# A change to a kernel

A Trainium2 kernel in Tile for eight cores. Each change is traced through the code before it is run; then its result is given, and at the end why.

## The inputs

From the reference program:

~~~python
D_MODEL = 1024
BATCH = 1
SEQ = 256
DEPTH = 1
DEC_BATCH = 1
DEC_SEQ = 1024
PAST_LEN = 128
N_ATTN_HEADS = 8
N_KV_HEADS = 2
ATTN_HEAD_DIM = 64
WINDOW = 128
ATTN_BLOCK = 128
ROPE_THETA = 10000.0
N_GLA_HEADS = 4
GLA_KEY_DIM = 64
GLA_VALUE_DIM = 128
GLA_GATE_RANK = 16
GLA_GATE_NORMALIZER = 16.0
GLA_CHUNK = 64
D_FF = 2816
EPS = 1e-6
ATTN_Q = N_ATTN_HEADS * ATTN_HEAD_DIM
ATTN_KV = N_KV_HEADS * ATTN_HEAD_DIM
GLA_QK = N_GLA_HEADS * GLA_KEY_DIM
GLA_V = N_GLA_HEADS * GLA_VALUE_DIM
MIX_WIDTH = ATTN_Q + GLA_V
IN_SPLIT_OFFSETS = [ATTN_Q, ATTN_Q + ATTN_KV, ATTN_Q + 2 * ATTN_KV, ATTN_Q + 2 * ATTN_KV + GLA_QK, ATTN_Q + 2 * ATTN_KV + 2 * GLA_QK, ATTN_Q + 2 * ATTN_KV + 2 * GLA_QK + GLA_V, ATTN_Q + 2 * ATTN_KV + 2 * GLA_QK + 2 * GLA_V, ATTN_Q + 2 * ATTN_KV + 2 * GLA_QK + 2 * GLA_V + GLA_GATE_RANK]
IN_PROJ_WIDTH = ATTN_Q + 2 * ATTN_KV + 2 * GLA_QK + 2 * GLA_V + 2 * GLA_GATE_RANK
kernel_name = 'hymba_swa_gla_macaron_encoder'
def setup_float32(seed: int = 0) -> dict:
    key = jax.random.key(0)
    ks = jax.random.split(key, 24)
    f32 = jnp.float32
    def w(k, shape, fan_in):
        return jax.random.normal(k, shape, f32) * (fan_in ** -0.5)
    def gain(k, shape):
        return 1.0 + 0.01 * jax.random.normal(k, shape, f32)
    return {
        'x_prompt': jax.random.normal(ks[0], (BATCH, SEQ, D_MODEL), f32),
        'x_sample': jax.random.normal(ks[1], (DEC_BATCH, DEC_SEQ, D_MODEL), f32),
        'norm_ffn1': gain(ks[2], (DEPTH, D_MODEL)),
        'w_ffn1_gate': w(ks[3], (DEPTH, D_MODEL, D_FF), D_MODEL),
        'w_ffn1_up': w(ks[4], (DEPTH, D_MODEL, D_FF), D_MODEL),
        'w_ffn1_down': w(ks[5], (DEPTH, D_FF, D_MODEL), D_FF),
        'norm_mix': gain(ks[6], (DEPTH, D_MODEL)),
        'w_in': w(ks[7], (DEPTH, D_MODEL, IN_PROJ_WIDTH), D_MODEL),
        'attn_sink': 0.5 * jax.random.normal(ks[8], (DEPTH, N_ATTN_HEADS), f32),
        'w_gla_decay_fwd': w(ks[9], (DEPTH, GLA_GATE_RANK, GLA_QK), GLA_GATE_RANK),
        'b_gla_decay_fwd': 0.1 * jax.random.normal(ks[10], (DEPTH, GLA_QK), f32),
        'w_gla_decay_bwd': w(ks[11], (DEPTH, GLA_GATE_RANK, GLA_QK), GLA_GATE_RANK),
        'b_gla_decay_bwd': 0.1 * jax.random.normal(ks[12], (DEPTH, GLA_QK), f32),
        'gla_out_norm': gain(ks[13], (DEPTH, GLA_VALUE_DIM)),
        'w_out': w(ks[14], (DEPTH, MIX_WIDTH, D_MODEL), MIX_WIDTH),
        'norm_ffn2': gain(ks[15], (DEPTH, D_MODEL)),
        'w_ffn2_gate': w(ks[16], (DEPTH, D_MODEL, D_FF), D_MODEL),
        'w_ffn2_up': w(ks[17], (DEPTH, D_MODEL, D_FF), D_MODEL),
        'w_ffn2_down': w(ks[18], (DEPTH, D_FF, D_MODEL), D_FF),
        'norm_final': gain(ks[19], (D_MODEL,)),
    }
def setup_float32(seed=0):
    import zlib
    import numpy as np
    out = dict(_drawn_inputs(seed))
    spreads = {}
    factors = {'norm_ffn1': 8.0,
     'norm_mix': 6.739,
     'attn_sink': 8.0,
     'b_gla_decay_fwd': 4.622,
     'b_gla_decay_bwd': 4.784,
     'gla_out_norm': 8.0,
     'norm_ffn2': 8.0,
     'norm_final': 5.676}
    for name, (base, spread) in spreads.items():
        noise = np.random.default_rng([zlib.crc32(name.encode()), seed]).standard_normal(out[name].shape)
        drawn = base * np.exp(spread * noise) if base else spread * noise
        out[name] = __import__('jax').numpy.asarray(drawn.astype(out[name].dtype))
    for name, factor in factors.items():
        out[name] = (out[name] * factor).astype(out[name].dtype)
    return out
def setup_inputs():
    return {k: jnp.asarray(v).astype(jnp.bfloat16) for k, v in setup_float32(0).items()}
~~~

## The kernel

This version passes the check below. Parts that the changes do not touch are left out, as marked.

~~~python
from contextlib import ExitStack
import numpy as np
import ml_dtypes
from concourse import bass, mybir
from concourse.libnrt import (
    PhysicalAddress,
    get_dma_mask_from_physical,
    logical_to_physical_core_id,
)
BF = mybir.dt.bfloat16
F32 = mybir.dt.float32
I32 = mybir.dt.int32
AF = mybir.ActivationFunctionType
OP = mybir.AluOpType
PE = mybir.EngineType.PE
ACT = mybir.EngineType.Activation
SP = mybir.EngineType.SP
POOL = mybir.EngineType.Pool
NT = 320
ARMS = 128
EPS = 1e-6
SUBS = ((128, 192), (0, 128))
BLK = ((0, 128), (128, 128), (256, 64))
def input_shard_spec():
    tok = (None, ("core_a", "core_b"), None)
    return {
        "x_prompt": tok,
        "x_sample": tok,
# ... lines 29 to 40 left out
def _tables():
# ... lines 42 to 93 left out
    t["idf"] = np.eye(128, dtype=np.float32)
    return t
NWARM = 24
def kernel(tc, ins, outs):
    nc = tc.nc
    V, S, G, T, D = nc.vector, nc.scalar, nc.gpsimd, nc.tensor, nc.sync
    tabs = {k: nc.inline_tensor(a, name="tab_" + k) for k, a in _tables().items()}
    pid = D.partition_id()
    par = pid % 2
    def arm_peer(arm, lg):
        pp = logical_to_physical_core_id(lg, arm.node_id_4, trn_type="TRN2")
        pa = PhysicalAddress.from_phys(pp)
        mask = get_dma_mask_from_physical(arm.pa.phys, pp)
        return dict(pid=pa.pnc, routing_id=pa.rid, dma_engine_mask=mask)
    def incs(arm, src, dst):
        a = logical_to_physical_core_id(src, arm.node_id_4, trn_type="TRN2")
        b = logical_to_physical_core_id(dst, arm.node_id_4, trn_type="TRN2")
        return bin(get_dma_mask_from_physical(a, b)).count("1")
    with ExitStack() as es:
        sb = es.enter_context(tc.sbuf_pool(name="sb", bufs=1))
        wk = es.enter_context(tc.sbuf_pool(name="wk", bufs=2))
        pg = es.enter_context(tc.psum_pool(name="pg", bufs=2))
        pb = es.enter_context(tc.psum_pool(name="pb", bufs=4))
        def bank(name, dt=F32):
            return pb.tile([128, 512 if dt == F32 else 1024], dt, name=name, tag="b")
        def dbank(name):
            return pg.tile([128, 2, 512], F32, name=name, tag="gu")
        ph = [0]
        placed = []
        tags = {}
        def st(shape, dt, name, tag=None, til=None):
            a, b = ph[0], ph[0] if til is None else til
            size = int(np.prod(shape[1:])) * (4 if dt == F32 else 2)
            size = -(-size // 32) * 32
            if tag in tags:
                off = tags[tag]
            else:
                off = 0
                for o, e in sorted((o, e) for o, e, x, y in placed if x <= b and a <= y):
                    if off + size <= o:
                        break
                    off = max(off, e)
                if tag:
                    tags[tag] = off
            placed.append((off, off + size, a, b))
            return sb.tile(shape, dt, name=name, tag=name, offset=off)
        def wt(shape, dt, name, tag):
            return wk.tile(shape, dt, name=name, tag=tag)
        last_mm = [None]
        def keep(t, n):
            for i in range(n):
                T.matmul(t[:, 1, 320:512], lhsT=ones[:], rhs=xm[:, i % 8, 0:192], start=True, stop=True)
        def mm(out, lhsT, rhs, start, stop):
            last_mm[0] = T.matmul(out, lhsT=lhsT, rhs=rhs, start=start, stop=stop)
        def bc(ap, n):
            return ap.unsqueeze(1).to_broadcast([ap.shape[0], n, ap.shape[1]])
        r1 = st([128, 8, NT], BF, "r1", til=9)
        r2 = [st([128, 4, 192], BF, "r2_0", til=9), st([128, 4, 192], BF, "r2_1", til=9), st([128, 8, 128], BF, "r2_2", til=9)]
        r3 = [st([128, 4, 192], BF, f"r3_{i}", til=9) for i in range(2)]
        YP = ((0, 512), (512, 384), (896, 128))
        r3e = [st([128, w], BF, f"r3e_{i}", til=9) for i, (_, w) in enumerate(YP)]
        rk = st([128, 3, NT], BF, "rk", til=9)
        rdc = st([128, 3, 4], F32, "rdc", til=9)
        gr = st([128, 3, 256], BF, "gr", til=9)
        rvt = st([128, 3, 192], BF, "rvt", til=9)
        rv = [rvt[:, j] for j in range(3)]
        fb0 = [st([128, 4, 512], BF, f"fb0{i}", til=9) for i in range(2)]
        fb = [None, st([128, 4, 1024], BF, "fb1", til=9), st([128, 2, 1024], BF, "fb2", til=9)]
        shared = [r1, rk, rdc, gr, rvt, *r2, *r3, *r3e, *fb0, *fb[1:]]
        cc = es.enter_context(
            tc.collective(replica_groups=[list(range(8))], shared_outs=[t[:] for t in shared], sems=24)
        )
        sems = list(cc.sems)
        def pair_sends(pairs):
            js = [(sems.pop(), dst, src) for dst, src in pairs]
            for arm in tc.SwitchCoreId([POOL], n=ARMS):
                peer = dict(
                    pid=arm.pa.pnc ^ 1,
                    routing_id=arm.pa.rid,
                    dma_engine_mask=get_dma_mask_from_physical(arm.pa.phys, arm.pa.phys ^ 1),
                )
                for sem, dst, src in js:
                    cc.remote_dma(dst, src, remote_sem=sem, **peer)
            return [lambda sem=sem, dst=dst: cc.wait_inc(sem, 16, acquire=[dst]) for sem, dst, src in js]
        def pair_send(dst, src):
            return pair_sends([(dst, src)])[0]
        es.enter_context(tc.manual_schedule(engines={PE, ACT, SP, POOL}))
        xs = [st([128, 1024], BF, f"xs{b}") for b in range(2)]
        xp = st([64, 1024], BF, "xp")
        cst = st([128, 1280], BF, "cst", til=9)
        idt = st([128, 128], BF, "idt", til=9)
        ident = idt[:]
        grow1 = st([8, 128], BF, "grow1")
        grow = st([25, 128], BF, "grow")
        def rows8(nm):
            return ins[nm][:].flatten().rearrange("(a b) -> a b", b=128)
        ones = st([128, 128], BF, "ones", til=9)
        V.memset(ones[:], 1.0)
        D.dma_start(out=xs[0][:], in_=ins["x_sample"][0, 0:128, :])
        S.dma_start(out=idt[:], in_=tabs["cst"][:, 0:128])
        G.dma_start(out=grow1[:], in_=rows8("norm_ffn1"))
        D.dma_start(out=xp[:], in_=ins["x_prompt"][0, :, :])
        S.dma_start(out=xs[1][:], in_=ins["x_sample"][0, 128:256, :])
        S.preload_act_table_set("natural_log_exp_and_others")
        FC = ((0, 2), (2, 4), (4, 6), (6, 8), (8, 10), (10, 11))
        def make_gu(i, til):
# ... lines 200 to 209 left out
            def gate(k, f):
                c = [j for j, (a, b) in enumerate(FC) if a <= f < b][0]
                o = (f - FC[c][0]) * 128
                return wg[c][:, k, o : o + 128], wu[c][:, k, o : o + 128]
            return gate, loads
        def make_d(i, til):
            wd = [st([128, 1024], BF, f"w{i}d{k}", til=til) for k in range(11)]
            loads = [(wd[k][:], ins[f"w_ffn{i}_down"][0, k * 128 : k * 128 + 128, :]) for k in range(11)]
            return wd, loads
        gate1, lg1 = make_gu(1, 9)
        wd1, ld1 = make_d(1, 2)
# ... lines 221 to 241 left out
        WK, WKS, WV, WGQ, WGK, WQ, WGG = 32, 160, 288, 608, 736, 864, 1120
# ... lines 243 to 277 left out
        def pump(n):
            for o, i in late[:n]:
                d = D.dma_start(out=o, in_=i)
                tc.add_manual_dep(
                    d.ins,
                    last_mm[0].ins.name,
                    mybir.DependencyInfo(mybir.DependencyClass.Sync, mybir.DependencyReason.DATA),
                    reason="paced weight load",
                )
            del late[:n]
# ... lines 288 to 292 left out
        xq = st([128, 8, NT], BF, "xq", til=1)
        warm = dbank("warm")
        def warmup(n):
            for i in range(n):
                T.matmul(warm[:, i % 2, 0:128], lhsT=ones[:], rhs=ones[:], start=True, stop=True)
        warmup(NWARM)
        tps = [bank("tp", BF) for mi in range(4)]
        tvs = [tp[:, 0 : 2 * NT].rearrange("p (a t) -> p a t", a=2) for tp in tps]
        gps = dbank("gps")
        for src, o, n in ((xs[0], 0, 128), (xp, 256, 64), (xs[1], 128, 128)):
            for m in range(8):
                T.transpose(tvs[m // 2][:, m % 2, o : o + n], src[:, 128 * m : 128 * m + 128], ident[0:n, 0:n])
            if o == 256:
                mm(gps[:, 0, 0:8], grow1[:], ident[0:8, 0:8], True, True)
                V.tensor_copy(out=gain1[:], in_=gps[:, 0, 0:8])
        warmup(6)
        for mi in range(4):
# ... lines 310 to 315 left out
            if mi:
                S.activation(xq[:, m - 1 : m + 1, :], tvs[mi][:], AF.Square)
        for mi in range(4):
            m = 2 * mi
# ... lines 320 to 322 left out
        def rstat(ss, n, name, scale):
            ln = wt([128, NT], F32, "ln", "t1")
            S.activation(ln[:, 0:n], ss, AF.Ln, bias=eps[:], scale=scale)
            r = st([128, n], F32, name, til=ph[0] + (ph[0] == 3))
            S.activation(r[:], ln[:, 0:n], AF.Exp, scale=-0.5)
            return r
        ph[0] = 1
        h1 = st([128, 11, NT], BF, "h1", til=2)
        def gu1(gu, f, w):
            for k in range(8):
                mm(gu[:, w, 0:NT], gate1(k, f)[w], xg[:, k, :], k == 0, k == 7)
        def act1(gu, f):
            tmp = wt([128, 2, NT], BF, "gutmp", "t1")
            V.tensor_tensor(out=tmp[:], in0=gu[:, :, 0:NT], in1=bc(R1[:], 2), op=OP.mult)
            sl = wt([128, NT], BF, "slt", "t2")
            S.activation(sl[:], tmp[:, 0, :], AF.Silu)
            V.tensor_tensor(out=h1[:, f, :], in0=tmp[:, 1, :], in1=sl[:], op=OP.mult)
        g01 = [dbank("gu"), dbank("gu")]
        gu1(g01[0], 0, 0)
        gu1(g01[1], 1, 0)
        ss = bank("ss")
        for k in (0, 1, 2, 3, 4, 5, 6, 7):
            mm(ss[:, 0:NT], ones[:], xq[:, k, :], k == 0, k == 7)
        R1 = rstat(ss[:, 0:NT], NT, "R1", 1.0 / 1024)
        S.preload_act_table_set("silu_and_others")
# ... lines 348 to 351 left out
        for f in range(2, 11):
            gu = dbank("gu")
            gu1(gu, f, 0)
            gu1(gu, f, 1)
            act1(gu, f)
        S.preload_act_table_set("natural_log_exp_and_others")
        ph[0] = 2
# ... lines 359 to 364 left out
        def down1(dn, m, ks):
            for k in ks:
                mm(dn[:, 0:NT], wd1[k][:, 128 * m : 128 * m + 128], h1[:, k, :], k == 0, k == 10)
                if m in (2, 4) and k == 4:
                    pump(2)
        def down1_out(dn, m):
            S.activation(s1[:, m, :], dn[:, 0:NT], AF.Copy, scale=0.5)
            V.scalar_tensor_tensor(
                out=x1[:, m, :], in0=dn[:, 0:NT], scalar=0.5, in1=xT[:, m, :], op0=OP.mult, op1=OP.add
            )
        def recv1(a, b):
            for m in range(a, b):
                V.tensor_tensor(out=x1[:, m, :], in0=x1[:, m, :], in1=r1[:, m, :], op=OP.add)
                if m not in XA:
                    V.tensor_scalar(out=xm[:, m, :], in0=x1[:, m, :], scalar1=gmix[:, m : m + 1], scalar2=None, op0=OP.mult)
        XA = ()
        def sq1(a, b):
            for m in range(a, b):
                if m in XA:
                    S.activation(xm[:, m, :], x1[:, m, :], AF.Copy, scale=gmix[:, m : m + 1])
                S.activation(xmq[:, m, :], x1[:, m, :], AF.Square)
        PIECES = ((0, 2), (2, 4), (4, 6), (6, 7), (7, 8))
        dns = [bank("dn"), bank("dn")]
        for m in range(2):
            down1(dns[m], m, range(10))
# ... lines 390 to 392 left out
        waits = [pair_send(r1[:, 0:2, :], s1[:, 0:2, :])]
        gpb = bank("gpb")
        for pi, (a, b) in enumerate(PIECES[1:], 1):
            for m in range(a, b):
                dn = bank("dn")
                down1(dn, m, range(11))
                down1_out(dn, m)
                if m == 2:
                    mm(gpb[:, 0:25], grow[:], ident[0:25, 0:25], True, True)
                    V.tensor_copy(out=gains[:], in_=gpb[:, 0:25])
            waits.append(pair_send(r1[:, a:b, :], s1[:, a:b, :]))
# ... lines 404 to 420 left out
        ORD = ((2, 1, 0), (0, 1, 2))
        C = st([128, 4, 3], F32, "C")
        diag = st([128, 4, 3, 128], BF, "diag")
        for c in range(4):
            j = ORD[c // 2][0]
            x = 3 * (c // 2) + j
            G.tensor_scalar(out=diag[:, c, j, :], in0=ident, scalar1=gm[:, x : x + 1], scalar2=None, op0=OP.mult)
        pr, ss = bank("pr"), bank("ss2")
        dk = dbank("dk")
        for k in range(8):
            mm(pr[:, 0:NT], win[:, k, 0:128], xm[:, k, :], k == 0, k == 7)
            for j, w in ((0, WK), (1, WKS)):
                mm(dk[:, j, 0:NT], win[:, k, w : w + 128], xm[:, k, :], k == 0, k == 7)
            mm(ss[:, 0:NT], ones[:], xmq[:, k, :], k == 0, k == 7)
        R = rstat(ss[:, 0:NT], NT, "Rm", 1.0 / 1024)
        V.tensor_tensor(out=rT[0:32, :], in0=pr[0:32, 0:NT], in1=R[0:32, :], op=OP.mult)
# ... lines 437 to 442 left out
        def ring(dst, src, half=False):
            sem = sems.pop()
            for arm in tc.SwitchCoreId([POOL], n=ARMS):
                lg = arm.logical
                base, r = lg - lg % 8, lg % 8
                g, p = r // 2, r % 2
                for j in range(3):
                    to = (g + 3 - j) % 4
                    part = (src[:, 0:256] if to > g else src[:, 256:512]) if half else src[:]
                    cc.remote_dma(dst[:, j, :], part, remote_sem=sem, **arm_peer(arm, base + 2 * to + p))
                tot = sum(incs(arm, base + 2 * ((g + j) % 4) + p, lg) for j in (1, 2, 3))
                cc.wait_inc(sem, tot, acquire=[dst[:]])
        ring(rk, kr)
        pump(1)
        nm = st([128, 10], F32, "nm", til=5)
        den = st([128, 10], F32, "den", til=5)
# ... lines 459 to 461 left out
        def kpiece(b, j):
            i = b - 1 + j
            if i < 0:
                return rk[:, 2, 128:256], rv[2][:, 64:128]
            if i > 1:
                return rk[:, 0, 0:128], rv[0][:, 0:64]
            return kr[:, 128 * i : 128 * i + 128], va[:, i, :]
        JO = (0, 2, 1)
        def scores(b, hs):
            us_ = []
            for h in hs:
                e64 = slice(64 * (h % 2), 64 * (h % 2) + 64)
                sp = bank("sp")
                mm(sp[:, 0:256], ident, amask[:, 256 * b : 256 * b + 256], True, False)
                mm(sp[:, 384:385], ident, sinkb[:, h : h + 1], False, False)
                order = [1, 2, 0] if b == 0 else [0, 1, 2]
                for x, j in enumerate(order):
                    mm(
                        sp[:, 128 * JO[j] : 128 * JO[j] + 128], qr[e64, h // 2, 128 * b : 128 * b + 128], kpiece(b, j)[0][e64, :],
                        False, x == 2,
                    )
                us_.append((4 * b + h, sp))
            return us_
        def pscores():
            us_ = []
            for hp in range(2):
                sp = bank("sp")
                mm(sp[:, 64:256], ident, amask[:, 512:704], True, False)
                mm(sp[:, 256:257], ident, sinkb[:, 8 + hp : 9 + hp], False, False)
                for e in range(2):
                    e64 = slice(64 * e, 64 * e + 64)
                    for s in range(4):
                        rhs = kr[e64, 256:320] if s == 0 else rk[e64, s - 1, 256:320]
                        mm(sp[e64, 64 * s : 64 * s + 64], qr[e64, hp, 256:320], rhs, False, s == 3)
                us_.append((8 + hp, sp))
            return us_
        def smax(units, w):
            for u, sp in units:
                V.tensor_reduce(out=nm[:, u : u + 1], in_=sp[:, 0 : w + 1], axis=mybir.AxisListType.X, op=OP.max, negate=True)
        def sexp(units, w):
            ps = []
            for u, sp in units:
                p_ = st([128, 386], BF, f"p_{u}", tag=f"p_{u % 4}{u // 8}", til=5)
                S.activation(p_[:, 0 : w + 1], sp[:, 0 : w + 1], AF.Exp, bias=nm[:, u : u + 1], accum_out=den[:, u : u + 1])
                ps.append((u, p_))
            return ps
        def snorm(ps, eng=V):
            u0, u1 = ps[0][0], ps[-1][0] + 1
            V.reciprocal(rden[:, u0:u1], den[:, u0:u1])
            out = []
            for u, p_ in ps:
                rd = st([128, 128], BF, f"rd_{u}", tag=f"rd_{u % 4}{u // 8}", til=5)
                eng.tensor_scalar(out=rd[:], in0=ident, scalar1=rden[:, u : u + 1], scalar2=None, op0=OP.mult)
                out.append((p_, rd))
            return out
        def probs(b, hs, ps):
            pts = []
            for h, (p_, rd) in zip(hs, ps):
                tp = bank("ptp")
                for j in range(3):
                    mm(tp[:, 128 * j : 128 * j + 128], p_[:, 128 * JO[j] : 128 * JO[j] + 128], rd[:], True, True)
                pt = st([128, 384], BF, f"pt{b}{h}", tag=f"pt{h}", til=5)
                if b == 0 and h % 2:
                    S.copy(out=pt[:], in_=tp[:, 0:384])
                else:
                    V.tensor_copy(out=pt[:], in_=tp[:, 0:384])
                pts.append(pt)
            return pts
        def attend(b, pts, out):
            for h in range(4):
                e, hp = h % 2, h // 2
                for j in range(3):
                    mm(out[64 * e : 64 * e + 64, hp, :], kpiece(b, j)[1], pts[h][:, 128 * j : 128 * j + 128], j == 0, j == 2)
            (V.tensor_copy if b else S.copy)(out=oma[:, :, 128 * b : 128 * b + 128], in_=out)
        def pprobs(ps):
            pts = []
            for hp in range(2):
                p_, rd = ps[hp]
                tp = bank("ptp")
                for s in range(4):
                    mm(tp[0:64, 128 * s : 128 * s + 128], p_[:, 64 * s : 64 * s + 64], rd[:], True, True)
                pt = st([64, 512], BF, f"ptq{hp}")
                if hp == 0:
# ... lines 545 to 547 left out
                pts.append(pt)
            return pts
        def pattend(pts):
            for hp in range(2):
                for e in range(2):
                    for s in range(4):
                        vv = va[0:64, 2, :] if s == 0 else rv[s - 1][0:64, 128:192]
                        mm(
                            oT[64 * e : 64 * e + 64, hp, 256:320], vv, pts[hp][:, 128 * s + 64 * e : 128 * s + 64 * e + 64], s == 0, s == 3
                        )
            V.tensor_copy(out=oma[:, :, 256:320], in_=oT[:, :, 256:320])
        dq = dbank("dq")
        def qproj(j):
            for k in range(8):
                mm(dq[:, j, 0:NT], win[:, k, WQ + 128 * j : WQ + 128 * j + 128], xm[:, k, :], k == 0, k == 7)
        qproj(0)
        pump(1)
        sn = bank("sn")
        for i, (o, n) in enumerate(BLK):
            mm(sn[0:n, i : i + 1], R[0:1, o : o + n], one[0:1, 0:1], True, True)
        z01, z2 = bank("z01"), bank("z2")
        for i, (o, n) in enumerate(BLK):
            dst = z01[:, 256 * i : 256 * i + 256] if i < 2 else z2[0:64, 0:256]
            mm(dst, rT[:, o : o + n], wdec[:], True, True)
        qproj(1)
        pump(1)
        la = st([128, 3, 256], BF, "la")
        zz = ((z01, 0, 128, 512), (z2, 2, 64, 256))
# ... lines 576 to 592 left out
        V.tensor_copy(out=rn[0:64, 2:3], in_=sn[0:64, 2:3])
        dg = dbank("dg")
        for j, w in ((0, WGQ), (1, WGK)):
            for k in range(8):
                mm(dg[:, j, 0:NT], win[:, k, w : w + 128], xm[:, k, :], k == 0, k == 7)
            pump(1)
            if j == 0:
                qp = dbank("qp")
                for jj in range(2):
                    mm(qp[:, jj, 0:NT], cst[:, 128:256], qraw[:, jj, :], True, True)
        qs = wt([128, 2, NT], BF, "qs", "t1")
        V.tensor_tensor(out=qs[:], in0=qp[:, :, 0:NT], in1=bc(csR[:, 1, :], 2), op=OP.mult)
# ... lines 605 to 608 left out
        def vblock(i):
            o, n = BLK[i]
            dvi = bank("dvi")
            for k in range(8):
                mm(dvi[0:n, 0:320], xm[:, k, o : o + n], win[:, k, WV : WV + 320], k == 0, k == 7)
            return dvi
        def vout(i, dvi):
            n = BLK[i][1]
            S.activation(gv[0:n, i, :], dvi[0:n, 64:320], AF.Copy, scale=rn[0:n, i : i + 1])
            V.tensor_scalar(out=va[0:n, i, :], in0=dvi[0:n, 0:64], scalar1=rn[0:n, i : i + 1], scalar2=None, op0=OP.mult)
        cb = dbank("cb")
        for i, (o, n) in enumerate(BLK):
            for d in range(2):
                tri = cst[:, 512 + 128 * d : 640 + 128 * d] if i < 2 else cst[0:64, 768 + 64 * d : 832 + 64 * d]
                ext = cst[:, 896:898] if i < 2 else cst[0:64, 898:900]
                lh = la[0:n, i, 128 * d : 128 * d + 128]
                mm(cb[:, d, o : o + n], lh, tri, True, True)
                mm(cb[:, d, 320 + 2 * i : 322 + 2 * i], lh, ext, True, True)
        sc = st([128, 2, 6], F32, "sc")
        S.activation(sc[:], cb[:, :, 320:326], AF.Exp)
# ... lines 629 to 632 left out
        dv0 = vblock(0)
        pump(1)
        vout(0, dv0)
        dt_ = st([128, 2, 3], F32, "dt")
# ... lines 637 to 658 left out
        vout(1, vblock(1))
        pump(2)
        kn = st([128, 8, 128], BF, "kn")
        ktp = [bank("ktpa"), bank("ktpb")]
        for c in range(8):
            i2, d = (c // 2, c % 2) if c < 6 else (c - 6, c - 6)
            pos = (0, 1, 2, 3, 6, 7, 4, 5)[c]
            o2, n2 = BLK[i2]
            mm(ktp[pos // 4][0:n2, 128 * (pos % 4) : 128 * (pos % 4) + 128], ke[:, d, o2 : o2 + n2], dsc[:, c, :], True, True)
        S.copy(out=kn[:, 0:4, :].rearrange("p a b -> p (a b)"), in_=ktp[0][:])
        V.tensor_copy(out=kn[:, 4:6, :].rearrange("p a b -> p (a b)"), in_=ktp[1][:, 0:256])
# ... lines 670 to 673 left out
        vout(2, vblock(2))
        pump(1)
        sc1 = scores(1, (0, 1))
        smax(sc1, 384)
        gmask = bc(cst[:, 1024:1280], 2)
        am = [st([128, 4, 128], BF, f"am{h}") for h in range(2)]
        aps = dbank("ap")
        for h in range(2):
            for i in range(2):
                for d in range(2):
                    c = (2 * i + d) * 128
                    o = 128 * i
                    mm(
                        aps[:, h, c : c + 128], ke[64 * h : 64 * h + 64, d, o : o + 128], qe[64 * h : 64 * h + 64, d, o : o + 128], True, True
                    )
        us, up = bank("us"), bank("up")
        def ustate(dst, parts):
            for h in range(2):
                for x, (c, i) in enumerate(parts):
                    n = BLK[i][1]
                    mm(
                        dst[64 * h : 64 * h + 64, :], kn[0:n, c, 64 * h : 64 * h + 64],
                        gv[0:n, i, 128 * h : 128 * h + 128], x == 0, x == len(parts) - 1,
                    )
# ... lines 698 to 703 left out
        S.copy(out=gs[:], in_=us[:])
        ring(gr, gs, half=True)
        ring(rvt, va[:].rearrange("p a b -> p (a b)"))
        for h in range(2):
# ... lines 708 to 726 left out
        for c in range(4):
            for x, j in enumerate(ORD[c // 2][1:]):
                V.tensor_scalar(out=diag[:, c, j, :], in0=ident, scalar1=C[:, c, j : j + 1], scalar2=None, op0=OP.mult)
        e1a = sexp(sc1, 384)
        ps1 = snorm(e1a, G)
        dgg = dbank("dgg")
        def ggproj(j):
            for k in range(8):
                mm(dgg[:, j, 0:NT], win[:, k, WGG + 128 * j : WGG + 128 * j + 128], xm[:, k, :], k == 0, k == 7)
        ggproj(0)
        pump(2)
        ggproj(1)
        pump(2)
        sg = st([128, 2, NT], BF, "sg")
        gt = st([128, 2, NT], F32, "gt", tag="gt")
# ... lines 742 to 745 left out
        S.activation(gt[:], sg[:], AF.Exp, scale=-1.0)
        sc1 = scores(1, (2, 3))
        smax(sc1, 384)
        og = dbank("og")
        sin = [bank("sina"), bank("sinb")]
        for c in range(4):
            for j in range(3):
                dst = sin[c % 2][:, 128 * (c // 2) : 128 * (c // 2) + 128]
                mm(dst, diag[:, c, j, :], gr[:, j, 128 * (c % 2) : 128 * (c % 2) + 128], j == 0, j == 2)
        SS = {}
        for d in range(2):
            for i in range(3):
                SS[d, i] = st([128, 128], BF, f"SS{d}{i}")
                src = sin[i == 2][:, 128 * d : 128 * d + 128]
                sc_ = sc[:, d, 2 * i + d : 2 * i + d + 1]
                if i == 1 - d:
                    V.scalar_tensor_tensor(out=SS[d, i][:], in0=src, scalar=kd[:, d : d + 1], in1=Us[:, d, :], op0=OP.mult, op1=OP.add)
                elif i == 2:
                    S.activation(SS[d, i][:], src, AF.Copy, scale=sc_)
                else:
                    V.tensor_scalar(out=SS[d, i][:], in0=src, scalar1=sc_, scalar2=None, op0=OP.mult)
        app = dgg[0:64, :, 320:448]
        for h in range(2):
            h64 = slice(64 * h, 64 * h + 64)
            for d in range(2):
                mm(app[:, h, 64 * d : 64 * d + 64], ke[h64, d, 256:320], qe[h64, d, 256:320], True, True)
        pump(1)
        for d in range(2):
            V.tensor_tensor(
                out=amp[0:64].rearrange("p (h d) c -> p h d c", d=2)[:, :, d, :],
                in0=app[:, :, 64 * d : 64 * d + 64],
                in1=bc(cst[0:64, 1024 + 128 * d : 1088 + 128 * d], 2),
                op=OP.mult,
            )
        e1b = sexp(sc1, 384)
        ps1 += snorm(e1b, G)
        S.activation(gt[:], gt[:], AF.Ln, bias=1.0)
        for h in range(2):
            for i, (o, n) in enumerate(BLK[:2]):
                for d in range(2):
                    mm(og[:, h, o : o + n], gv[:, i, 128 * h : 128 * h + 128], am[h][:, 2 * i + d, :], i + d == 0, False)
        for h in range(2):
            h64 = slice(64 * h, 64 * h + 64)
            for i, (o, n) in enumerate(BLK):
                for d in range(2):
                    mm(og[:, h, o : o + n], SS[d, i][h64, :], qe[h64, d, o : o + n], False, False)
        for h in range(2):
            for d in range(2):
                mm(og[:, h, 256:320], gv[:, 2, 128 * h : 128 * h + 128], amp[:, 2 * h + d, :], False, d == 1)
        pump(3)
        osq = st([128, 2, NT], BF, "osq")
        gt2 = st([128, 2, NT], BF, "gt2")
        S.activation(osq[:], og[:, :, 0:NT], AF.Square)
        S.activation(gtb[:], gt[:], AF.Exp, scale=-1.0)
        V.tensor_tensor(out=sg[:], in0=ggr[:], in1=gtb[:], op=OP.mult)
        V.scalar_tensor_tensor(out=gt2[:], in0=og[:, :, 0:NT], scalar=ggla, in1=sg[:], op0=OP.mult, op1=OP.mult)
        pt1 = probs(1, (0, 1), ps1[0:2])
        psc = pscores()
        pump(2)
        smax(psc, 256)
        pt1 += probs(1, (2, 3), ps1[2:4])
        epa = sexp(psc, 256)
        psp = snorm(epa)
        gln = st([128, 2, NT], BF, "gln", tag="gtb")
        glt = st([128, 2, NT], F32, "glt", tag="gt")
        gss = dbank("gss")
        for h in range(2):
            mm(gss[:, h, 0:NT], ones[:], osq[:, h, :], True, True)
        S.activation(glt[:], gss[:, :, 0:NT], AF.Ln, bias=eps[:], scale=1.0 / 128)
        S.activation(gln[:], glt[:], AF.Exp, scale=-0.5)
        V.tensor_tensor(out=omg[:], in0=gt2[:], in1=gln[:], op=OP.mult)
        oT = dbank("oT")
        attend(1, pt1, oT[:, :, 128:256])
        pump(6)
        ph[0] = 4
        wd2, ld2 = make_d(2, 9)
        late.extend(ld2)
        late.append((gfin[:], ins["norm_final"][:].partition_broadcast(128)))
        x2, xf, xfq = [], [], []
        for si, (o, n) in enumerate(SUBS):
            x2.append(x1[:, :, o : o + n])
            xf.append(st([128, 8, n], BF, f"xf_{si}", til=9))
            xfq.append(st([128, 8, n], BF, f"xfq_{si}", til=9))
        s2 = [st([128, 8, n], BF, f"s2_{i}") for i, (_, n) in enumerate(SUBS)]
        xb2 = st([128, 8, 128], BF, "xb2", til=9)
        omix = [oma[:, 0], oma[:, 1], omg[:, 0], omg[:, 1]]
        def oproj(si, items, kss=((2, 3), (0, 1))):
            o, n = SUBS[si]
            for ks in kss:
                for bank_ap, ms in items:
                    for x, m in enumerate(ms):
                        for k in ks:
                            mm(
                                bank_ap[:, x * n : x * n + n], wout[:, k, 128 * m : 128 * m + 128], omix[k][:, o : o + n],
                                x == 0 and k == 2, k == 1 and x == len(ms) - 1,
                            )
            return [(ms, b_[:, 0 : len(ms) * n].rearrange("p (m t) -> p m t", t=n)) for b_, ms in items]
        def oev(si, part):
            ms, ov = part
            sl_ = slice(ms[0], ms[-1] + 1)
            S.copy(out=s2[si][:, sl_, :], in_=ov)
        def oadd(si, part):
            ms, ov = part
            sl_ = slice(ms[0], ms[-1] + 1)
            V.tensor_tensor(out=x2[si][:, sl_, :], in0=ov, in1=x2[si][:, sl_, :], op=OP.add)
        def orecv(si, parts, r):
            base = parts[0][0][0]
            for ms, ov in parts:
                sl_ = slice(ms[0], ms[-1] + 1)
                V.tensor_tensor(out=x2[si][:, sl_, :], in0=x2[si][:, sl_, :], in1=r[:, ms[0] - base : ms[-1] + 1 - base, :], op=OP.add)
                for m in ms:
                    if m % 2 == 0:
                        V.tensor_scalar(out=xf[si][:, m, :], in0=x2[si][:, m, :], scalar1=gffn2[:, m : m + 1], scalar2=None, op0=OP.mult)
                    else:
                        S.activation(xf[si][:, m, :], x2[si][:, m, :], AF.Copy, scale=gffn2[:, m : m + 1])
        ppt = pprobs(psp)
        da = dbank("opa")
        ia = [(da[:, 0, :], (0, 1)), (da[:, 1, :], (2, 3))]
        oproj(0, ia, ((2, 3),))
        pattend(ppt)
        ib = [(bank("op_"), (4, 5)), (bank("op_"), (6, 7))]
        oproj(0, ib, ((2, 3),))
        pa_ = oproj(0, ia, ((0, 1),))
        for p_ in pa_:
            oev(0, p_)
        wa = pair_send(r2[0][:], s2[0][:, 0:4, :])
        pb_ = oproj(0, ib, ((0, 1),))
        for p_ in pb_:
            oev(0, p_)
        wb = pair_send(r2[1][:], s2[0][:, 4:8, :])
        for p_ in pa_:
            oadd(0, p_)
        for p_ in pb_:
            oadd(0, p_)
        sc0 = scores(0, (0, 1))
        smax(sc0, 384)
        e0a = sexp(sc0, 384)
        sc0 = scores(0, (2, 3))
        smax(sc0, 384)
        e0a += sexp(sc0, 384)
        wa()
        orecv(0, pa_, r2[0])
        wb()
        orecv(0, pb_, r2[1])
        ps0 = snorm(e0a)
        ph[0] = 5
        h2 = [st([128, 11, n], BF, f"h2_{si}") for si, (_, n) in enumerate(SUBS)]
        R2 = [None, None]
        def stat2(si):
            n = SUBS[si][1]
            for m0 in range(0, 8, 4):
                S.activation(xfq[si][:, m0 : m0 + 4, :], x2[si][:, m0 : m0 + 4, :], AF.Square)
            ss = bank("ss3")
            for k in range(8):
                mm(ss[:, 0:n], ones[:], xfq[si][:, k, :], k == 0, k == 7)
            if si == 0:
                R2[si] = rstat(ss[:, 0:n], n, f"R2_{si}", 1.0 / 1024)
            else:
                nv_, na, r = (st([128, n], F32, f"q{c}") for c in range(3))
                ni = st([128, n], I32, "qi")
                V.tensor_scalar(out=nv_[:], in0=ss[:, 0:n], scalar1=1.0 / 1024, scalar2=EPS, op0=OP.mult, op1=OP.add)
                V.tensor_scalar(out=ni[:], in0=nv_[:].bitcast(I32), scalar1=1, scalar2=None, op0=OP.arith_shift_right)
                V.tensor_scalar(out=ni[:], in0=ni[:], scalar1=-1, scalar2=0x5F3759DF, op0=OP.mult, op1=OP.add)
                cur = ni[:].bitcast(F32)
                for it in range(3):
                    V.tensor_tensor(out=na[:], in0=cur, in1=cur, op=OP.mult)
                    V.scalar_tensor_tensor(out=na[:], in0=nv_[:], scalar=-0.5, in1=na[:], op0=OP.mult, op1=OP.mult)
                    V.scalar_tensor_tensor(out=r[:], in0=na[:], scalar=1.5, in1=cur, op0=OP.add, op1=OP.mult)
                    cur = r[:]
                R2[si] = r
        def gu2(si, f0, nf):
            n = SUBS[si][1]
            gu = dbank("gu2")
            for w in range(2):
                for f in range(f0, f0 + nf):
                    for k in range(8):
                        mm(gu[:, w, (f - f0) * n : (f - f0) * n + n], gate2(k, f)[w], xf[si][:, k, :], k == 0, k == 7)
            return gu
        def gu2_halves(si, f0, nf):
            n = SUBS[si][1]
            gu = dbank("gu2")
            for k0 in (0, 4):
                for w in range(2):
                    for f in range(f0, f0 + nf):
                        for k in range(k0, k0 + 4):
                            mm(
                                gu[:, w, (f - f0) * n : (f - f0) * n + n], gate2(k, f)[w], xf[si][:, k, :],
                                k == 0 and f == f0, k == 7 and f == f0 + nf - 1,
                            )
            return gu
        def act2(si, f0, nf, gu):
            n = SUBS[si][1]
            tmp = wt([128, 2, 512], BF, "gutmp2", "t1")
            V.tensor_tensor(
                out=tmp[:, :, 0 : nf * n].rearrange("p w (f t) -> p w f t", t=n),
                in0=gu[:, :, 0 : nf * n].rearrange("p w (f t) -> p w f t", t=n),
                in1=R2[si][:].unsqueeze(1).unsqueeze(1).to_broadcast([128, 2, nf, n]),
                op=OP.mult,
            )
            sl = wt([128, 512], BF, "slt2", "t2")
            S.activation(sl[:, 0 : nf * n], tmp[:, 0, 0 : nf * n], AF.Silu)
            V.tensor_tensor(
                out=h2[si][:, f0 : f0 + nf, :].rearrange("p f t -> p (f t)"), in0=tmp[:, 1, 0 : nf * n], in1=sl[:, 0 : nf * n], op=OP.mult
            )
        tiles0 = [(f, min(2, 11 - f)) for f in range(0, 11, 2)]
        g0 = gu2_halves(0, *tiles0[0])
        pump(len(late) - 12)
        stat2(0)
        pt0 = probs(0, (0, 1, 2, 3), ps0)
        attend(0, pt0, bank("oT0")[:, 0:256].rearrange("p (a t) -> p a t", a=2))
        pc_ = oproj(1, [(bank("op_"), (0, 1, 2, 3)), (bank("op_"), (4, 5, 6, 7))])
        for p_ in pc_:
            oev(1, p_)
        wc = pair_send(r2[2][:], s2[1][:])
        for p_ in pc_:
            oadd(1, p_)
        g1 = gu2(0, *tiles0[1])
        pump(4)
        S.preload_act_table_set("silu_and_others")
        act2(0, *tiles0[0], g0)
        act2(0, *tiles0[1], g1)
        act2(0, *tiles0[2], gu2(0, *tiles0[2]))
        pump(2)
        wc()
        orecv(1, pc_, r2[2])
        V.tensor_copy(out=xb2[:], in_=x2[1])
        act2(0, *tiles0[3], gu2(0, *tiles0[3]))
        pump(2)
        stat2(1)
        for t in tiles0[4:]:
            act2(0, *t, gu2(0, *t))
            pump(2)
        act2(1, 0, 2, gu2(1, 0, 2))
        s3 = [st([128, 8, 192], BF, "s3_0"), st([128, 1024], BF, "s3_1")]
        y0 = st([128, 8, 192], BF, "y0")
        y0q = st([128, 8, 192], BF, "y0q")
        def yrecv(m0):
            waits[5 + m0 // 4]()
            V.tensor_tensor(out=y0[:, m0 : m0 + 4, :], in0=x2[0][:, m0 : m0 + 4, :], in1=r3[m0 // 4][:], op=OP.add)
            S.activation(y0q[:, m0 : m0 + 4, :], y0[:, m0 : m0 + 4, :], AF.Square)
        for m0 in range(0, 8, 4):
            for ma in (m0, m0 + 2):
                dn = bank("dn2")
                dnv = dn[:, 0:384].rearrange("p (m t) -> p m t", t=192)
                for m in (ma, ma + 1):
                    for k in range(11):
                        mm(dnv[:, m - ma, :], wd2[k][:, 128 * m : 128 * m + 128], h2[0][:, k, :], k == 0, k == 10)
                S.activation(s3[0][:, ma : ma + 2, :], dnv, AF.Copy, scale=0.5)
                V.scalar_tensor_tensor(
                    out=x2[0][:, ma : ma + 2, :], in0=dnv, scalar=0.5, in1=x2[0][:, ma : ma + 2, :], op0=OP.mult, op1=OP.add
                )
                if ma == 4:
                    yrecv(0)
            waits.append(pair_send(r3[m0 // 4][:], s3[0][:, m0 : m0 + 4, :]))
        g1 = gu2(1, 2, 3)
        yrecv(4)
        ssn = st([128, 8], F32, "ssn")
        V.memset(ssn[:], 1.0)
        rr = st([128, 4], F32, "rr")
        sqj = st([128, 512], BF, "sqj")
        ssy = bank("ssy")
        yts = []
        OB = ((1, 0, 128), (2, 128, 64))
        for i, o, n in OB:
            yt = bank("yt", BF)
            for m in range(8):
                T.transpose(yt[0:n, 128 * m : 128 * m + 128], y0[:, m, o : o + n], ident)
            yts.append(yt)
            if i == 1:
                for i_, o_, n_ in OB:
                    for m in range(8):
                        mm(ssy[0:n_, i_ : i_ + 1], y0q[:, m, o_ : o_ + n_], ones[:, 0:1], m == 0, m == 7)
        col = {}
        for i, o, n in OB:
            col[i] = [st([128, 1], F32, f"n{c}{i}") for c in range(3)], st([128, 1], I32, f"ni{i}")
        for i, o, n in OB:
# ... lines 1022 to 1050 left out
        for (i, o, n), yt in zip(OB, yts):
# ... lines 1052 to 1055 left out
            else:
# ... lines 1057 to 1062 left out
                ])])
        act2(1, 2, 3, g1)
        act2(1, 5, 4, gu2(1, 5, 4))
        act2(1, 9, 2, gu2(1, 9, 2))
        S.preload_act_table_set("natural_log_exp_and_others")
        y1 = st([128, 1024], BF, "y1")
# ... lines 1069 to 1071 left out
        for i, (c0, w) in enumerate(YP):
            ye = bank("ye")
            yes.append(ye)
            for k in range(11):
# ... lines 1076 to 1082 left out
        for i, (c0, w) in enumerate(YP):
            waits[7 + i]()
            cs = slice(c0, c0 + w)
            V.scalar_tensor_tensor(out=y1[:, cs], in0=yes[i][:, 0:w], scalar=0.5, in1=r3e[i][:], op0=OP.mult, op1=OP.add)
            S.activation(sqj[:, 0:w], y1[:, cs], AF.Square, accum_out=ssn[:, i : i + 1])
            if i == 1:
                V.tensor_tensor(out=bsum[:], in0=ssn[:, 0:1], in1=ssn[:, 1:2], op=OP.add)
# ... lines 1090 to 1098 left out
~~~

## The check

Each version is built for the chip and then run in the instruction-level simulator with its race detector on. The run must end, and the outputs must be finite and agree with the reference within bounds. A version can fail by a data race, a semaphore race, a deadlock, NaN or inf, wrong values, a read of memory that it has not written, or a refusal by the build. The simulator fills memory that was never written with NaN and refuses most reads of bytes that still belong to an earlier tile. Tile gives a tile its slot at its first write; tiles of one tag take their slots in the order in which the code first writes them, while other ready work may be reordered; a deadlock over slots is found when the kernel is built.

## Change 1, to the kernel above

~~~diff
--- before.py
+++ after.py
@@ -143,6 +143,9 @@
         def keep(t, n):
             for i in range(n):
                 T.matmul(t[:, 1, 320:512], lhsT=ones[:], rhs=xm[:, i % 8, 0:192], start=True, stop=True)
+        def keep2(t, n):
+            for i in range(n):
+                T.matmul(t[:, 1, 384:512], lhsT=ones[:], rhs=ones[:], start=True, stop=True)
         def mm(out, lhsT, rhs, start, stop):
             last_mm[0] = T.matmul(out, lhsT=lhsT, rhs=rhs, start=start, stop=stop)
         def bc(ap, n):
@@ -792,7 +795,7 @@
         for h in range(2):
             for d in range(2):
                 mm(og[:, h, 256:320], gv[:, 2, 128 * h : 128 * h + 128], amp[:, 2 * h + d, :], False, d == 1)
-        pump(3)
+        pump(5)
         osq = st([128, 2, NT], BF, "osq")
         gt2 = st([128, 2, NT], BF, "gt2")
         S.activation(osq[:], og[:, :, 0:NT], AF.Square)
@@ -801,7 +804,7 @@
         V.scalar_tensor_tensor(out=gt2[:], in0=og[:, :, 0:NT], scalar=ggla, in1=sg[:], op0=OP.mult, op1=OP.mult)
         pt1 = probs(1, (0, 1), ps1[0:2])
         psc = pscores()
-        pump(2)
+        pump(3)
         smax(psc, 256)
         pt1 += probs(1, (2, 3), ps1[2:4])
         epa = sexp(psc, 256)
@@ -816,7 +819,7 @@
         V.tensor_tensor(out=omg[:], in0=gt2[:], in1=gln[:], op=OP.mult)
         oT = dbank("oT")
         attend(1, pt1, oT[:, :, 128:256])
-        pump(6)
+        pump(3)
         ph[0] = 4
         wd2, ld2 = make_d(2, 9)
         late.extend(ld2)
@@ -863,38 +866,36 @@
         ia = [(da[:, 0, :], (0, 1)), (da[:, 1, :], (2, 3))]
         oproj(0, ia, ((2, 3),))
         pattend(ppt)
-        ib = [(bank("op_"), (4, 5)), (bank("op_"), (6, 7))]
-        oproj(0, ib, ((2, 3),))
         pa_ = oproj(0, ia, ((0, 1),))
         for p_ in pa_:
             oev(0, p_)
         wa = pair_send(r2[0][:], s2[0][:, 0:4, :])
-        pb_ = oproj(0, ib, ((0, 1),))
+        pb_ = oproj(0, [(bank("op_"), (4, 5)), (bank("op_"), (6, 7))])
         for p_ in pb_:
             oev(0, p_)
         wb = pair_send(r2[1][:], s2[0][:, 4:8, :])
         for p_ in pa_:
             oadd(0, p_)
+        sc0 = scores(0, (0, 1))
+        g0 = dbank("gu2")
+        keep2(g0, 10)
+        wa()
+        orecv(0, pa_, r2[0])
         for p_ in pb_:
             oadd(0, p_)
-        sc0 = scores(0, (0, 1))
-        smax(sc0, 384)
-        e0a = sexp(sc0, 384)
-        sc0 = scores(0, (2, 3))
-        smax(sc0, 384)
-        e0a += sexp(sc0, 384)
-        wa()
-        orecv(0, pa_, r2[0])
+        sc0 += scores(0, (2, 3))
+        keep2(g0, 10)
         wb()
         orecv(0, pb_, r2[1])
-        ps0 = snorm(e0a)
+        smax(sc0, 384)
         ph[0] = 5
         h2 = [st([128, 11, n], BF, f"h2_{si}") for si, (_, n) in enumerate(SUBS)]
         R2 = [None, None]
+        def squares2(si):
+            for m0 in range(0, 8, 4):
+                S.activation(xfq[si][:, m0 : m0 + 4, :], x2[si][:, m0 : m0 + 4, :], AF.Square)
         def stat2(si):
             n = SUBS[si][1]
-            for m0 in range(0, 8, 4):
-                S.activation(xfq[si][:, m0 : m0 + 4, :], x2[si][:, m0 : m0 + 4, :], AF.Square)
             ss = bank("ss3")
             for k in range(8):
                 mm(ss[:, 0:n], ones[:], xfq[si][:, k, :], k == 0, k == 7)
@@ -921,9 +922,8 @@
                     for k in range(8):
                         mm(gu[:, w, (f - f0) * n : (f - f0) * n + n], gate2(k, f)[w], xf[si][:, k, :], k == 0, k == 7)
             return gu
-        def gu2_halves(si, f0, nf):
+        def gu2_halves(gu, si, f0, nf):
             n = SUBS[si][1]
-            gu = dbank("gu2")
             for k0 in (0, 4):
                 for w in range(2):
                     for f in range(f0, f0 + nf):
@@ -932,7 +932,6 @@
                                 gu[:, w, (f - f0) * n : (f - f0) * n + n], gate2(k, f)[w], xf[si][:, k, :],
                                 k == 0 and f == f0, k == 7 and f == f0 + nf - 1,
                             )
-            return gu
         def act2(si, f0, nf, gu):
             n = SUBS[si][1]
             tmp = wt([128, 2, 512], BF, "gutmp2", "t1")
@@ -948,9 +947,15 @@
                 out=h2[si][:, f0 : f0 + nf, :].rearrange("p f t -> p (f t)"), in0=tmp[:, 1, 0 : nf * n], in1=sl[:, 0 : nf * n], op=OP.mult
             )
         tiles0 = [(f, min(2, 11 - f)) for f in range(0, 11, 2)]
-        g0 = gu2_halves(0, *tiles0[0])
+        gu2_halves(g0, 0, *tiles0[0])
         pump(len(late) - 12)
+        e0a = sexp(sc0[0:2], 384)
+        squares2(0)
         stat2(0)
+        e0a += sexp(sc0[2:4], 384)
+        ps0 = snorm(e0a)
+        g1 = gu2(0, *tiles0[1])
+        pump(4)
         pt0 = probs(0, (0, 1, 2, 3), ps0)
         attend(0, pt0, bank("oT0")[:, 0:256].rearrange("p (a t) -> p a t", a=2))
         pc_ = oproj(1, [(bank("op_"), (0, 1, 2, 3)), (bank("op_"), (4, 5, 6, 7))])
@@ -959,8 +964,6 @@
         wc = pair_send(r2[2][:], s2[1][:])
         for p_ in pc_:
             oadd(1, p_)
-        g1 = gu2(0, *tiles0[1])
-        pump(4)
         S.preload_act_table_set("silu_and_others")
         act2(0, *tiles0[0], g0)
         act2(0, *tiles0[1], g1)
@@ -968,13 +971,15 @@
         pump(2)
         wc()
         orecv(1, pc_, r2[2])
+        squares2(1)
         V.tensor_copy(out=xb2[:], in_=x2[1])
         act2(0, *tiles0[3], gu2(0, *tiles0[3]))
         pump(2)
+        act2(0, *tiles0[4], gu2(0, *tiles0[4]))
+        pump(2)
         stat2(1)
-        for t in tiles0[4:]:
-            act2(0, *t, gu2(0, *t))
-            pump(2)
+        act2(0, *tiles0[5], gu2(0, *tiles0[5]))
+        pump(2)
         act2(1, 0, 2, gu2(1, 0, 2))
         s3 = [st([128, 8, 192], BF, "s3_0"), st([128, 1024], BF, "s3_1")]
         y0 = st([128, 8, 192], BF, "y0")
~~~

### Trace

1. The diff, hunk by hunk.
 - `keep2(t, n)`: n matmuls of `ones` by `ones` into `t[:, 1, 384:512]`.
 - `pump(3)`, `pump(2)`, `pump(6)` become 5, 3, 3.
 - `ib` loses its early (2,3) half; its two "op_" banks (tag "b") now take one `oproj` call with the default `kss`.
 - Both score pairs are written before any exponent, four "sp" banks in all. `g0` (tag "gu") is created early and written by `keep2` twice. `smax` runs once, over four units.
 - `squares2` is split from `stat2`. `gu2_halves` receives `gu` and returns nothing.
 - `sexp`, `snorm`, `g1` and `pump(4)` move around `stat2(0)`.
 - `squares2(1)` comes earlier and `stat2(1)` later.

2. `keep2` legality and bounds. `dbank` is `[128, 2, 512]` F32, two banks. The output is 128 columns of bank 1, with 128 rows from the 128 columns of `ones`, in bf16. `ones` is set by `V.memset(ones[:], 1.0)` with `til=9`. Everything is written and legal.

3. Does `keep2` spoil the accumulation in `g0`? `gu2_halves(g0, 0, 0, 2)` writes columns 0:384 of each half, since n=192 and nf=2. All 20 `keep2` matmuls precede it on PE, and the Trainium skill's PSUM and TensorE pages state that matmuls complete in program order. In bank 1 the first real matmul has `k == 0 and f == f0`, so start clears the whole bank's bits. Then f=1, k=0 has no start, finds columns 192:384 clear and overwrites. The k0=4 pass accumulates. `act2` reads `gu[:, :, 0 : nf * n]`, that is 0:384, so the ones-products at 384:512 are never read. The suspicion is closed by `k == 0 and f == f0`.

4. The two "gu" slots. First writes run `gss`, `oT`, `da`, `g0`, `g1`. `da` needs the `gss` slot, freed by the ACT `Ln`. `g0`'s first write, now in `keep2`, needs the `oT` slot, freed after `V.tensor_copy(out=oma[:, :, 256:320], in_=oT[:, :, 256:320])`. That copy depends on `pattend`, earlier on PE. The following `oproj(0, ia, ((0, 1),))` already needs its result. `g1` needs `da`, whose last reader is `oadd(0, p_)` over `pa_`; `orecv` uses only `ms` and never reads `ov`. The third gate block then waits for `act2` of `g0`, which PE does not block. No cycle.

5. The four "b" slots. After `ptp`, `ptp` the order is op_0, op_1, sp0, sp1, sp2, sp3.
 - sp0 and sp1 replace the `ptp` banks, whose copies feed `pattend`.
 - sp2 and sp3 replace the op banks, which need `oev` (ACT) and `oadd` over `pb_` (DVE). `oadd` is now traced after `orecv(0, pa_, r2[0])`, which waits on `wa()`. Can that wait on PE work behind sp2? The peer's `wa` send needs only its own `oev` on `pa_`, issued before scores on both cores. No.
 - `smax` needs all four sp banks, which are complete by then.
 - ss3 needs sp0 released by `sexp(sc0[0:2], 384)`.

6. ACT against PE after that. ACT order: odd-m `orecv` copies, `sexp` of two, `squares2(0)`, `rstat`, `sexp` of two, later copies. PE order: `gu2_halves`, `stat2(0)` matmuls, `g1`, `probs`. The stat matmuls need `xfq` and the sp0 slot, both earlier on ACT. `rstat` then needs those matmuls, ahead of `g1` on PE. `probs` needs later slots: sp1 is freed by the first `sexp`, sp2 and sp3 by the second, ss3 by `Ln`. Each predecessor lies earlier on its queue, so the chain ends.

7. Did `oproj` of the op banks stay correct? Each bank starts at x=0, k=2, and the x=1 columns have clear bits there. Passes (2,3) then (0,1) accumulate, with stop at k=1 and the last x. Splitting or joining the calls gives the same sequence per bank.

8. Score data. `sexp` is called with slices `sc0[0:2]` and `sc0[2:4]`; units carry u=0..3, so `nm` and `den` columns match. `snorm(e0a)` takes u0=0, u1=4 after both halves. `probs` zips four heads with four pairs. The values are unchanged.

9. Phases. `sexp` and `snorm` now run with `ph[0] = 5`. Tags `p_00`..`p_30` and `rd_00`..`rd_30` already have offsets from block 1, placed with `til=5`, so `h2` and `R2_0` avoid them. `nm` and `den` also have `til=5`. `rden`'s declaration is not among the printed lines; if its life ended before phase 5, `R2_0` could share its bytes. Nothing printed shows that, so this stays a residual risk. `s2[1]` has a life of phase 4 only, yet `oev(1, p_)` and the `wc` send still precede the first `act2` write to `h2`, and `R2_0` was already written before `oev(1, p_)`. That order is unaltered.

10. Weight loads. 3+2+6 = 11 and 5+3+3 = 11, so the same items have left `late` before `ld2` is added. `pump(len(late) - 12)` leaves eleven `wd2` items plus `gfin`, so all of `gate2` has been loaded before `g1` reads f=2,3. `g0` still precedes that pump, behind the same earlier total. `pump(4)` now issues `wd2[0..3]` before `attend(0)`. They live in phases 4 to 9, apart from tiles placed as live there. The declarations of `va`, `oma` and `wout` are left out, so their lives cannot be confirmed. The same holds for the two loads moved ahead within phase 3.

11. Statistics and activation tables. `squares2(0)` follows both `orecv` calls and precedes `stat2(0)`. `squares2(1)` follows `orecv(1, pc_, r2[2])`, and `stat2(1)` reads `xfq[1]` later. `R2[1]` is set before `act2(1, 0, 2, ...)`. All `Exp` and `Ln` calls here still precede `S.preload_act_table_set("silu_and_others")`, and `stat2(1)` uses DVE arithmetic instead of `Ln`. The "t1" order remains `ln`, then `gutmp2`.

12. Semaphores. Sends and waits keep the order wa, wb, `wa()`, `wb()`, wc, `wc()`, with one semaphore popped per send. Removing the early `ib` half removes no wait. No count changes.

13. Weighing. No fault follows from the printed lines. The riskiest new access is `keep2` into the live `g0` bank, closed by the start flag of `gu2_halves` and the 0:384 read. What remains is hidden lifetimes, chiefly `rden` and the tiles beside the earlier loads. The forecast is a pass.

Verdict before the run: it passes the check (chance of passing: 83 in 100).

### Result

The version passed the check.

## Why change 1 passed

A near version deadlocked:

~~~text
concourse.bass_interp.DeadlockException: Deadlock detected!
Tile ss3_4396 (needed by I-4397, InstMatmult from kernel.py::150) is waiting for a slot of tag 'b' of pool 'pb' (bufs=4); all of that tag's slots are held by sp_4292, sp_4298, sp_4324, sp_4330.
If the tiles on a line above must be live at the same time, raise bufs= for their tag or give some of them another tag.
Core 0, ins I-4398, InstMatmult from kernel.py::150 deadlocked waiting for instruction I-4397, InstMatmult from kernel.py::150 to start in instruction I-4398
Core 0, ins I-4399, InstMatmult from kernel.py::150 deadlocked waiting for instruction I-4398, InstMatmult from kernel.py::150 to start in instruction I-4399
[cut]
~~~

From that version to this one:

~~~diff
--- before.py
+++ after.py
@@ -950,7 +950,8 @@
         gu2_halves(g0, 0, *tiles0[0])
         pump(len(late) - 12)
+        e0a = sexp(sc0[0:2], 384)
         squares2(0)
         stat2(0)
-        e0a = sexp(sc0, 384)
+        e0a += sexp(sc0[2:4], 384)
         ps0 = snorm(e0a)
         g1 = gu2(0, *tiles0[1])
~~~

The riskiest place is the four-slot tag `"b"` of `pb` at `stat2(0)`. The change keeps four score banks (`sc0 = scores(0, (0, 1))`, then `sc0 += scores(0, (2, 3))`) open until their exponents are traced. `stat2` then takes a fifth tile, `ss = bank("ss3")`.

In the passing order `e0a = sexp(sc0[0:2], 384)` stands before `squares2(0)` and `stat2(0)`. Its `Exp` is the last reader of the first two sp banks, so a slot frees before the first `ss3` matmul needs one.

The near version had `e0a = sexp(sc0, 384)` after `stat2(0)`. All four last readers then stood behind `rstat`'s `Ln` on ACT, which reads `ss3`, while `ss3` waited for a slot only those readers could free. The message says this: `ss3_4396` waits for tag 'b' (bufs=4), held by `sp_4292, sp_4298, sp_4324, sp_4330`. The cycle through `Ln` is likely, since the printed part names only the slot wait and the PE instructions behind it.

The deciding rule, a slot returns only after its tile's last access, comes from the Tile rules, and the message fits it. In the kernel before change 1, every `sexp` of these banks was traced before `stat2(0)`, which protected it.

On a chip. No chip run of this version is shown, and a pass in the simulator leaves that open.

The trace in hindsight. The forecast was right. Step 5 decided it, with "ss3 needs sp0 released by `sexp(sc0[0:2], 384)`", and step 6 followed ACT and PE in order: that `sexp`, then `squares2(0)`, then `rstat`. The near run confirms the dependence.

One count in step 10 is false: it speaks of two loads moved ahead within phase 3, but five move, two from the old `pump(2)` to `pump(5)` and three from the old `pump(6)` to `pump(3)`. The other steps hold, and the verdict did not turn on that count. Recounted: 3+2+6 and 5+3+3 are both 11; four sp banks fill four slots; `keep2` makes 20 matmuls into columns 384:512, outside 0:384.

Step 9 rested on the undisplayed declaration of `rden`, and step 10 on undisplayed lifetimes. The pass settles both for the simulator only. The last step named `keep2` as the riskiest access, while the slot order of steps 5 and 6 was the tighter place.

To carry over. When a change holds several PSUM tiles of one tag open longer, count them against `bufs` at the next tile of that tag, and check that a last reader of one of them is queued ahead of anything that waits on the new tile.
